# Hybrid layer of differential attention, mLSTM, cross-attention and squared-ReLU MLP

A Trainium2 kernel in raw Bass, and a series of changes to it. Each change is traced through the code, then its result is given.

The kernel runs one layer over 512 tokens of width 2048: a mixer with differential attention and an mLSTM, then cross-attention to a 256-row memory, then a chunked MLP. The large weights arrive in granules through four `raw` slots; the Activation and Vector engines split each into a high and a low part, and the PE multiplies both parts into the four `acc` banks, while the four `aux` banks serve transposes, scores and per-unit matmuls. The Pool engine builds the constants and turns sums of squares into reciprocal RMS values with `inv_rms`. Each engine runs its own instruction stream, and explicit semaphores order every hand-over. Many dependent instructions within the Pool, Activation or Vector engine are ordered by `Steps`, which increments an engine's own semaphore and waits for the new count.

## The inputs

The reference program's inputs, by name, type and shape:

~~~text
x: float32 [1, 512, 2048]
mem: float32 [1, 256, 2048]
norm_mix: float32 [1, 2048]
w_in: float32 [1, 2048, 10248]
b_igate: float32 [1, 4]
b_fgate: float32 [1, 4]
conv_w: float32 [1, 4, 1024]
conv_b: float32 [1, 1024]
lam_q1: float32 [1, 64]
lam_k1: float32 [1, 64]
lam_q2: float32 [1, 64]
lam_k2: float32 [1, 64]
attn_norm: float32 [1, 128]
mlstm_norm: float32 [1, 1024]
w_attn_br: float32 [1, 1024, 2048]
w_mlstm_br: float32 [1, 1024, 2048]
w_out: float32 [1, 2048, 2048]
norm_cross: float32 [1, 2048]
norm_mem: float32 [1, 2048]
w_cq: float32 [1, 2048, 512]
w_ckv: float32 [1, 2048, 1024]
w_co: float32 [1, 512, 2048]
norm_mlp: float32 [1, 2048]
w_up: float32 [1, 2048, 8192]
w_down: float32 [1, 8192, 2048]
norm_final: float32 [2048]
~~~

## The kernel

This version passes the check below. Parts that the changes do not touch are left out, as marked.

~~~python
import math
from contextlib import ExitStack
import numpy as np
import concourse.bass as bass
from concourse import mybir
F32 = mybir.dt.float32
F32R = mybir.dt.float32r
ACT = mybir.ActivationFunctionType
ALU = mybir.AluOpType
AX = mybir.AxisListType.X
P = 128
SEQ = 512
D = 2048
NT = SEQ // P
KD = D // P
MEM = 256
MT = MEM // P
HEADS = 8
QK = 64
MH = 4
MV = 256
CH = 4
CONV = 4
D_FF = 4 * D
EPS = 1e-6
LAM_INIT = 0.8 - 0.6 * math.exp(-0.3 * 0)
BLK = 512
GR = 4
FF_CHUNK = 1024
FF_TILES = FF_CHUNK // P
N_FF = D_FF // FF_CHUNK
MASKED = -1.0e30
C_Q, C_V, C_MQK, C_MV, C_MO = 0, 2048, 3072, 4096, 5120
C_IF, C_GATES = 6144, 6152
G_CKV, G_QK, G_V, G_GATE, G_MO, G_MQK, G_MV = 0, 8, 24, 32, 64, 72, 80
G_ABR, G_MBR, G_OUT, G_CQ, G_CO, G_FF = 88, 96, 104, 120, 124, 128
B_CKV, B_QK, B_V, B_GATE, B_MO, B_MQK, B_MV = 0, 2, 6, 8, 16, 18, 20
B_ABR, B_MBR, B_OUT, B_CQ, B_CROSS, B_CO, B_FF = 22, 26, 30, 34, 35, 36, 40
FF_GR = 2 * 4 + 4 * 2
FF_BLK = 6
def uses_before(blk, m):
    return blk - (1 if m >= 2 and blk >= 2 else 0)
def fulls_before(blk):
    if blk < 2:
        return 3 * blk
    return 3 * (blk - (1 if blk > B_CROSS else 0)) - 2
class Steps:
    def __init__(self, eng, sem):
        self.eng, self.sem, self.n, self.turn = eng, sem, 0, 0
    def __call__(self, ins):
        self.n += 1
        ins.then_inc(self.sem, 1)
        self.eng.wait_ge(self.sem, self.turn + self.n)
def hybrid_layer(nc, x, mem, norm_mix, w_in, b_igate, b_fgate, conv_w, conv_b, lam_q1, lam_k1, lam_q2, lam_k2,
                 attn_norm, mlstm_norm, w_attn_br, w_mlstm_br, w_out, norm_cross, norm_mem, w_cq, w_ckv, w_co,
                 norm_mlp, w_up, w_down, norm_final, out):
    ds = bass.ds
    KB = 1024
    NG = NT * MH
    def at(name, offset, shape, dt=F32):
        return nc.alloc_sbuf_tensor_at(name, shape, dt, offset=int(offset))
    cursor = [(nc.sbuf_base + 63) // 64 * 64]
    def const(name, shape, dt=F32):
        a = at(name, cursor[0], shape, dt)
        cursor[0] += (int(np.prod(shape[1:])) * 4 + 31) // 32 * 32
        return a
# ... lines 67 to 69 left out
    above = const("above", [P, P])
    alibi = const("alibi", [P, SEQ])
    vec = const("vec", [P, P])
    wif_raw = const("wif_raw", [P, KD, 2 * MH])
    wif_hi = const("wif_hi", [P, KD, 2 * MH], F32R)
    wif_lo = const("wif_lo", [P, KD, 2 * MH], F32R)
    bif = const("bif", [P, 2 * MH])
    lam_s = const("lam_s", [1, 4])
    neg_lam = const("neg_lam", [P, 1])
    half_neg = const("half_neg", [P, 8])
    gain_att = const("gain_att", [P, 1])
    ss_mem, var_mem, rs_mem = (const(f"{n}_mem", [P, MT]) for n in ("ss", "var", "rs"))
    ss_x, var_x, rs_x = (const(f"{n}_x", [P, NT]) for n in ("ss", "var", "rs"))
    neg_max, prob_sum, prob_inv, prob_max = (const(n, [P, 2]) for n in ("neg_max", "prob_sum", "prob_inv", "prob_max"))
    prob_scale = const("prob_scale", [P, 1])
    o_ms, o_var, o_rs = (const(n, [P, 1]) for n in ("o_ms", "o_var", "o_rs"))
    gif = const("gif", [P, NT, 2 * MH])
    gate_col = {n: const(f"g_{n}", [P, NG]) for n in
                ("logf", "neg_f", "abs_f", "exp_f", "ln_f", "b", "total", "u", "m_prev", "m_last", "m", "neg_m", "u_max")}
# ... lines 89 to 97 left out
    RAW = cursor[0]
    V_MIX, V_MEM, V_CROSS, V_MLP, V_TAP, V_CB, V_ATT, V_ML, N_VEC = 0, 16, 32, 48, 64, 96, 104, 105, 113
# ... lines 100 to 102 left out
    A = RAW + 64 * KB
# ... lines 104 to 113 left out
    R = A + 64 * KB
# ... lines 115 to 136 left out
    S = R2 + 32 * KB + 256
# ... lines 138 to 155 left out
    CK = S + 13 * KB
# ... lines 157 to 160 left out
    acc = [nc.alloc_psum_tensor(f"acc{m}", [P, BLK], F32) for m in range(4)]
    aux = [nc.alloc_psum_tensor(f"aux{m}", [P, BLK], F32) for m in range(4)]
    gates_dram = nc.dram_tensor("gates_scratch", [10, P, 4 * SEQ], F32).ap()
    sem = nc.alloc_semaphore
    vec_loaded, lam_loaded, if_loaded, fin_loaded, mo_loaded, x_again = (
        sem(n) for n in ("vec_loaded", "lam_loaded", "if_loaded", "fin_loaded", "mo_loaded", "x_again"))
# ... lines 167 to 180 left out
    qh_ready, scores_full, max_ready, probs_ready, mix_ready, mixT_full, mixT_ready = (
        sem(n) for n in ("qh_ready", "scores_full", "max_ready", "probs_ready", "mix_ready", "mixT_full", "mixT_ready"))
    att_full, att_ms, att_rs, att_scaled, attT_full, att_hi, att_lo = (
        sem(n) for n in ("att_full", "att_ms", "att_rs", "att_scaled", "attT_full", "att_hi", "att_lo"))
    wif_hi_ok, wif_lo_ok, if_full, abs_ready, soft_ready, logf_ready, cum_full, u_ready, uT_full, cm_ready, cm_full = (
        sem(n) for n in ("wif_hi_ok", "wif_lo_ok", "if_full", "abs_ready", "soft_ready", "logf_ready", "cum_full",
                         "u_ready", "uT_full", "cm_ready", "cm_full"))
    pack_ready, weight_ready, conv_first, silu_exp, mqk_ready, state_zero = (
        sem(n) for n in ("pack_ready", "weight_ready", "conv_first", "silu_exp", "mqk_ready", "state_zero"))
    diag_ready, dqk_full, e_ready, w_ready, n_full, c_full, c_ready = (
        sem(n) for n in ("diag_ready", "dqk_full", "e_ready", "w_ready", "n_full", "c_full", "c_ready"))
    inter_ready, den_ready, h_sq, h_rs_ok, h_ready, hT_full, hm_ready, hm_hi, hm_lo = (
        sem(n) for n in ("inter_ready", "den_ready", "h_sq", "h_rs_ok", "h_ready", "hT_full", "hm_ready", "hm_hi", "hm_lo"))
    ys_ready, y_hi, y_lo, x1_sq, c_stat, c_rs_ok, x1T_full, x1T_hi, x1T_lo = (
        sem(n) for n in ("ys_ready", "y_hi", "y_lo", "x1_sq", "c_stat", "c_rs_ok", "x1T_full", "x1T_hi", "x1T_lo"))
    cs_full, cmax_ready, cexp_ready, cprob_ready, cT_full, cT_act, cT_dve, co_full, co_hi, co_lo = (
        sem(n) for n in ("cs_full", "cmax_ready", "cexp_ready", "cprob_ready", "cT_full", "cT_act", "cT_dve",
                         "co_full", "co_hi", "co_lo"))
    x2_sq, x2T_full, x2T_hi, x2T_lo, relu_ready, hid_hi, hid_lo, x3_sq, f_stat, f_rs_ok, out_ready = (
        sem(n) for n in ("x2_sq", "x2T_full", "x2T_hi", "x2T_lo", "relu_ready", "hid_hi", "hid_lo", "x3_sq",
                         "f_stat", "f_rs_ok", "out_ready"))
    def wait_bank(eng, blk, m, n_last, turn=0, per=4, last_bank=3):
        if m < last_bank:
            eng.wait_ge(bank_full, turn * 3 + (fulls_before(blk) + m + 1))
        else:
            eng.wait_ge(granule_used, turn * per + (n_last + 1))
    def freed(blk, m, turn=0):
        return turn + (uses_before(blk, m) + 1)
# ... lines 209 to 211 left out
    def rows(w):
        return w[0].rearrange("(k p) n -> p k n", p=P)
    w_in_v, w_abr_v, w_mbr_v, w_out_v = rows(w_in), rows(w_attn_br), rows(w_mlstm_br), rows(w_out)
    w_cq_v, w_ckv_v, w_co_v, w_up_v, w_down_v = rows(w_cq), rows(w_ckv), rows(w_co), rows(w_up), rows(w_down)
    def cols(k, n=P):
        return slice(k * n, (k + 1) * n)
# ... lines 218 to 221 left out
        def load(n, slot, src, turn=0, per=0):
            if n >= 4:
                sp.wait_ge(lo_ready, turn * per + (n - 3))
            sp.dma_start(raw[slot][:], src).then_inc(raw_loaded[slot], 16)
# ... lines 226 to 244 left out
        def wide_blocks(w, first_granule, first_column, first, blocks):
            with sp.Fori(first, blocks) as i:
                for g in range(4):
                    load(first_granule + g, g, w[:, GR * g:GR * g + GR, ds(i * BLK + first_column, BLK)], turn=i, per=4)
# ... lines 249 to 254 left out
        def gate_tile(k):
            if 2 <= k < KD + 2:
                sp.wait_ge(bank_free[(k - 2) % 4], freed(B_ABR + (k - 2) // 4, (k - 2) % 4))
            elif k >= KD + 2:
                sp.wait_ge(ys_ready, k - 1 - KD)
            sp.dma_start(gate_in[k % 2][:], gates_dram[k // 4, :, cols(k % 4, SEQ)]).then_inc(gate_loaded[k % 2], 16)
# ... lines 261 to 299 left out
            sp.wait_ge(out_ready, t + 1)
            sp.dma_start(out_v[:, t, :], xs[:, t, :]).then_inc(out_stored, 16)
        sp.wait_ge(out_stored, NT * 16)
    @block.gpsimd
    def _(pool):
        step = Steps(pool, pool_step)
        step(nc.gpsimd.memset(ident[:], 0.0))
        nc.gpsimd.affine_select(out=ident[:], in_=ident[:], compare_op=ALU.not_equal, fill=1.0, base=0,
                                pattern=[[-1, P]], channel_multiplier=1).then_inc(pool_const, 1)
        step(nc.gpsimd.memset(half_neg[:], -0.5))
        nc.gpsimd.memset(ones[:], 1.0).then_inc(pool_const, 1)
        step(nc.gpsimd.memset(tri[:], 1.0))
        nc.gpsimd.affine_select(out=tri[:], in_=tri[:], compare_op=ALU.is_ge, fill=0.0, base=0,
                                pattern=[[1, P]], channel_multiplier=-1).then_inc(pool_const, 1)
        step(nc.gpsimd.memset(above[:], 0.0))
        nc.gpsimd.affine_select(out=above[:], in_=above[:], compare_op=ALU.is_ge, fill=MASKED, base=0,
                                pattern=[[1, P]], channel_multiplier=-1).then_inc(pool_const, 1)
        inv = int(QK ** 0.5)
        step(nc.gpsimd.iota(alibi[:], pattern=[[inv, SEQ]], base=-inv * (SEQ - P), channel_multiplier=-inv,
                            allow_small_or_imprecise_dtypes=True))
        nc.gpsimd.affine_select(out=alibi[:], in_=alibi[:], compare_op=ALU.is_ge, fill=MASKED, base=SEQ - P,
                                pattern=[[-1, SEQ]], channel_multiplier=1).then_inc(pool_const, 1)
        def inv_rms(out_ap, var, sums, width, done):
            step(nc.gpsimd.tensor_scalar(var, sums, 1.0 / width, EPS, ALU.mult, ALU.add))
            nc.gpsimd.tensor_tensor(out_ap, var, half_neg[:, 0:var.shape[1]], ALU.pow).then_inc(done, 1)
        for t in range(MT):
            pool.wait_ge(mem_ss, t + 1)
            inv_rms(rs_mem[:, t:t + 1], var_mem[:, t:t + 1], ss_mem[:, t:t + 1], D, mem_rs)
        for t in range(NT):
            pool.wait_ge(x_ss, t + 1)
            inv_rms(rs_x[:, t:t + 1], var_x[:, t:t + 1], ss_x[:, t:t + 1], D, x_rs)
        base = step.n
        with pool.Fori(0, HEADS * NT) as i:
            step.turn = i
            pool.wait_ge(att_ms, i + 1)
            pool.wait_ge(pool_const, 5)
            inv_rms(o_rs[:], o_var[:], o_ms[:], P, att_rs)
        step.turn, step.n = 0, base + HEADS * NT
        base = step.n
        with pool.Fori(0, NG) as i:
            step.turn = i
            pool.wait_ge(h_sq, i + 1)
            pool.wait_ge(pool_const, 5)
            inv_rms(h_rs[:], h_var[:], h_ms[:], MV, h_rs_ok)
        step.turn, step.n = 0, base + NG
        pool.wait_ge(c_stat, 1)
        inv_rms(c_rs[:], c_var[:], c_sum[:], D, c_rs_ok)
        pool.wait_ge(f_stat, 1)
        inv_rms(f_rs[:], f_var[:], f_sum[:], D, f_rs_ok)
    @block.scalar
    def _(act):
        step = Steps(act, act_step)
        def split(n, turn=0, per=0):
            act.wait_ge(raw_loaded[n % 4], turn * (per * 4) + (n // 4 + 1) * 16)
            if n >= 2:
                act.wait_ge(granule_used, turn * per + (n - 1))
            nc.scalar.activation(whi[n % 2][:], raw[n % 4][:], ACT.Copy).then_inc(hi_ready, 1)
        def evac(blk, m, n_last, dst, src, turn=0, last_bank=3):
            wait_bank(act, blk, m, n_last, turn, last_bank=last_bank)
            nc.scalar.activation(dst, src, ACT.Copy).then_inc(bank_free[m], 1)
        def transposed_hi(k, full, bank, dst, gain, done):
            act.wait_ge(full, k + 1)
            nc.scalar.activation(dst, bank, ACT.Identity, scale=vec[:, gain + k:gain + k + 1]).then_inc(done, 1)
        for t in range(MT):
            act.wait_ge(m_loaded[t], 16)
            nc.scalar.activation(mem_junk[t][:], mem_sb[:, t, :], ACT.Square, accum_out=ss_mem[:, t:t + 1]).then_inc(mem_ss, 1)
        act.wait_ge(vec_ready, 1)
        for k in range(KD):
            transposed_hi(k, memT_full, aux[k % 4][:, 0:MEM], memT_hi[:, k, :], V_MEM, memT_hi_ok)
        split(G_CKV)
        for g in range(4):
            act.wait_ge(x_loaded[g], 16)
            nc.scalar.activation(x_junk[g][:], xs[:, g, :], ACT.Square, accum_out=ss_x[:, g:g + 1]).then_inc(x_ss, 1)
            split(G_CKV + g + 1)
        act.wait_ge(lam_dots, 1)
        nc.scalar.activation(lam_s[0:1, 2:4], lam_s[0:1, 0:2], ACT.Exp).then_inc(lam_exp, 1)
        for m in range(4):
            evac(B_CKV, m, G_CKV + 3, ckT[:, m, :], acc[m][:, 0:MEM])
# ... lines 378 to 383 left out
        def plain_blocks(blk, n, count, dst):
            with act.Fori(0, count) as i:
                for g in range(4):
                    split(n + g + 1, i, 4)
                for m in range(4):
                    evac(blk, m, n + 3, dst(i, m), acc[m][:], turn=i)
# ... lines 390 to 392 left out
        def gate_evac(blk, m, n_last, turn):
            wait_bank(act, blk, m, n_last, turn)
            nc.scalar.activation(gate_out[:, m, :], acc[m][:], ACT.Tanh, scale=0.5).then_inc(bank_free[m], 1)
        def gate_store(blk, turn, first):
            act.wait_ge(bank_free[3], freed(blk, 3, turn))
            act.dma_start(gates_dram[ds(turn + first, 1)].rearrange("a p n -> p (a n)"),
                          gate_out[:].rearrange("p k t -> p (k t)")).then_inc(gate_stored, 16)
        def attention_head(h, first):
            for g in range(NT):
                n, done = (g + 1) * P, h * NT + (g + 1)
                act.wait_ge(max_ready, done)
                for mp in range(2):
                    ins = nc.scalar.activation(score[g % 2][:, mp, 0:n], score[g % 2][:, mp, 0:n], ACT.Exp,
# ... lines 406 to 409 left out
                if g == 3:
                    if not first:
                        act.wait_ge(gate_stored, h * 16)
                    gate_evac(B_GATE, 0, G_GATE + 3, h)
                act.wait_ge(mixT_full, done)
                nc.scalar.activation(wmixT[:, 0:n], aux[2][:, 0:n], ACT.Copy).then_inc(mixT_ready, 1)
                if g == 3:
                    gate_evac(B_GATE, 1, G_GATE + 3, h)
                act.wait_ge(att_full, done)
                nc.scalar.activation(junk[:, 0:P], aux[3][:, 0:P], ACT.Square, accum_out=o_ms[:]).then_inc(att_ms, 1)
                if g == 3:
                    gate_evac(B_GATE, 2, G_GATE + 3, h)
# ... lines 422 to 428 left out
        for j in range(2):
            for g in range(4):
                if (j, g) == (0, 0):
                    act.wait_ge(abs_ready, 1)
                    step(nc.scalar.activation(gate_col["exp_f"][:], gate_col["abs_f"][:], ACT.Exp, scale=-1.0))
                    nc.scalar.activation(gate_col["ln_f"][:], gate_col["exp_f"][:], ACT.Ln, bias=1.0).then_inc(soft_ready, 1)
                split(G_MO + 4 * j + g + 1)
                if j == 1:
                    for k in (2 * g, 2 * g + 1):
                        nc.scalar.activation(br_hi[:, k, :], aqT[:, k, :], ACT.Copy).then_inc(att_hi, 1)
            if j == 0:
                act.wait_ge(pack_ready, 1)
                nc.scalar.activation(weight[:], pack[:], ACT.Exp).then_inc(weight_ready, 1)
            act.wait_ge(gate_stored, (8 + j) * 16)
            for m in range(4):
                gate_evac(B_MO + j, m, G_MO + 4 * j + 3, 0)
            gate_store(B_MO + j, 0, 8 + j)
        def silu_exponential(k):
            act.wait_ge(bank_free[k % 4], freed(B_MQK + k // 4, k % 4))
            if k >= 2:
                act.wait_ge(mqk_ready, k - 1)
            nc.scalar.activation(sig_e[k % 2][:], mqkT[:, k, :], ACT.Exp, scale=-1.0).then_inc(silu_exp, 1)
        act.wait_ge(gate_stored, 10 * 16)
        for j in range(2):
            for g in range(4):
                split(G_MQK + 4 * j + g + 1)
                if j == 1:
                    silu_exponential(g)
            for m in range(4):
                k = 4 * j + m
                wait_bank(act, B_MQK + j, m, G_MQK + 4 * j + 3)
                nc.scalar.activation(mqkT[:, k, :], acc[m][:], ACT.Identity, scale=vec[:, V_TAP + 24 + k:V_TAP + 25 + k],
                                     bias=vec[:, V_CB + k:V_CB + k + 1]).then_inc(conv_first, 1)
        act.wait_ge(att_lo, HEADS)
        for j in range(2):
            for g in range(4):
# ... lines 465 to 470 left out
        def unit_first(u):
            act.wait_ge(dqk_full, u + 1)
            nc.scalar.activation(ew[:], aux[0][:, 0:P], ACT.Exp, bias=gate_col["u"][:, u:u + 1]).then_inc(e_ready, 1)
        def unit_second(u):
            act.wait_ge(n_full, u + 1)
            nc.scalar.activation(inter[:], aux[1][:, 0:MV + 1], ACT.Identity, scale=weight[:, 0, u:u + 1]).then_inc(inter_ready, 1)
            act.wait_ge(den_ready, u + 1)
            nc.scalar.activation(inter[:, 0:MV], num[:, 0:MV], ACT.Square, scale=den[:, 2:3],
                                 accum_out=h_ms[:]).then_inc(h_sq, 1)
        for g in range(8):
            unit_first(2 * g)
# ... lines 482 to 484 left out
            unit_second(2 * g + 1)
        act.wait_ge(hm_ready, 2 * NG)
        for k in range(KD // 2):
            nc.scalar.activation(br_hi[:, k, :], hmT[:, k, :], ACT.Copy).then_inc(hm_hi, 1)
# ... lines 489 to 494 left out
        def squares(blk, m, j, done, before, turn=0):
            act.wait_ge(bank_free[m], freed(blk, m, turn))
            if before is not None:
                act.wait_ge(done, before)
            nc.scalar.activation(junk[:], xs[:, m, cols(j, BLK)], ACT.Square, accum_out=x_sums[:, m, j:j + 1]).then_inc(done, 1)
# ... lines 500 to 510 left out
        def cross_exponentials(h):
            act.wait_ge(cmax_ready, h + 1)
            for t in range(NT):
                nc.scalar.activation(cprob[h % 2][:, t, :], aux[t // 2][:, cols(t % 2, MEM)], ACT.Exp,
                                     bias=c_nm[:, t:t + 1], scale=c_scale[:, t:t + 1],
                                     accum_out=c_den[:, t:t + 1]).then_inc(cexp_ready, 1)
# ... lines 517 to 524 left out
        def mlp_input_hi(j):
            for k in range(4 * j, 4 * j + 4):
                transposed_hi(k, x2T_full, aux[k % 4][:], act_hi[:, k, :], V_MLP, x2T_hi)
# ... lines 528 to 534 left out
        def hidden_hi(i, k):
            act.wait_ge(bank_free[k % 4], freed(B_FF + k // 4, k % 4, i * FF_BLK))
            nc.scalar.activation(br_hi[:, k, :], sq_t[k % 2][:], ACT.Copy).then_inc(hid_hi, 1)
# ... lines 538 to 560 left out
    def _(dve):
        step = Steps(dve, dve_step)
        def split(n, turn=0, per=0):
            dve.wait_ge(hi_ready, turn * per + (n + 1))
            nc.vector.tensor_tensor(wlo[n % 2][:], raw[n % 4][:], whi[n % 2][:].bitcast(F32), ALU.subtract).then_inc(lo_ready, 1)
        def transposed_lo(k, hi_ok, bank, dst, hi, gain, done):
            dve.wait_ge(hi_ok, k + 1)
            nc.vector.scalar_tensor_tensor(out=dst, in0=bank, scalar=vec[:, gain + k:gain + k + 1], in1=hi.bitcast(F32),
                                           op0=ALU.mult, op1=ALU.subtract).then_inc(done, 1)
        dve.wait_ge(vec_full, 1)
        nc.vector.tensor_copy(vec[:, 0:N_VEC], aux[3][:, 0:N_VEC]).then_inc(vec_ready, 1)
        dve.wait_ge(vec_ready, 1)
        nc.vector.tensor_scalar(gain_att[:], vec[:, V_ATT:V_ATT + 1], 1.0 - LAM_INIT, None, ALU.mult)
        for t in range(MT):
            dve.wait_ge(mem_rs, t + 1)
            nc.vector.tensor_scalar(mem_sb[:, t, :], mem_sb[:, t, :], rs_mem[:, t:t + 1], None, ALU.mult).then_inc(mem_scaled, 1)
        for k in range(KD):
            transposed_lo(k, memT_hi_ok, aux[k % 4][:, 0:MEM], memT_lo[:, k, :], memT_hi[:, k, :], V_MEM, memT_lo_ok)
# ... lines 579 to 582 left out
        for g in range(4):
            split(G_CKV + g + 1)
            dve.wait_ge(x_rs, g + 1)
            nc.vector.tensor_scalar(xs[:, g, :], xs[:, g, :], rs_x[:, g:g + 1], None, ALU.mult).then_inc(x_scaled, 1)
        dve.wait_ge(lam_exp, 1)
        step(nc.vector.tensor_tensor(lam_s[0:1, 0:1], lam_s[0:1, 3:4], lam_s[0:1, 2:3], ALU.subtract))
        nc.vector.tensor_scalar(lam_s[0:1, 1:2], lam_s[0:1, 0:1], -LAM_INIT, None, ALU.add).then_inc(lam_val, 1)
        for g in range(4):
            for k in range(4 * g, 4 * g + 4):
                transposed_lo(k, xT_hi_ok, aux[k % 4][:], act_lo[:, k, :], act_hi[:, k, :], V_MIX, xT_lo_ok)
            split(G_CKV + 5 + g)
        dve.wait_ge(lam_full, 1)
        nc.vector.tensor_copy(neg_lam[:], aux[0][:, 0:1])
        with dve.Fori(0, 6) as i:
            for g in range(4):
                split(G_QK + g + 1, i, 4)
        dve.wait_ge(pool_const, 5)
        base = step.n
        def attention_output(h, g):
            dve.wait_ge(att_rs, h * NT + (g + 1))
            nc.vector.tensor_scalar(o_sb[:], aux[3][:, 0:P], o_rs[:], None, ALU.mult).then_inc(att_scaled, 1)
        def attention_transposed(h, g):
            dve.wait_ge(attT_full, h * NT + (g + 1))
            nc.vector.tensor_scalar(aqT[:, ds(h, 1), cols(g)].rearrange("p a t -> p (a t)"), aux[3][:, P:2 * P], gain_att[:],
                                    None, ALU.mult)
        steps_per_head = 1 + NT * 4
        with dve.Fori(0, HEADS) as h:
            step.turn = h * steps_per_head
            step(nc.vector.tensor_scalar(alibi[:], alibi[:], 0.5, None, ALU.mult))
            nc.vector.tensor_copy(kh[:], akT[:, ds(h, 1), :].rearrange("p a t -> p (a t)"))
            nc.vector.tensor_copy(qh[:], aqT[:, ds(h, 1), :].rearrange("p a t -> p (a t)")).then_inc(qh_ready, 1)
            for g in range(NT):
                n, done = (g + 1) * P, h * NT + (g + 1)
                dve.wait_ge(scores_full, done)
                dve.wait_ge(pool_const, 5)
                nc.vector.tensor_tensor_reduce(out=score[g % 2][:, 0, 0:n], in0=aux[0][:, 0:n],
                                                in1=alibi[:, SEQ - n:SEQ], scale=1.0, scalar=-3.0e38, op0=ALU.add,
                                                op1=ALU.max, accum_out=prob_max[:, 0:1])
                step(nc.vector.tensor_tensor_reduce(out=score[g % 2][:, 1, 0:n], in0=aux[1][:, 0:n],
                                                    in1=alibi[:, SEQ - n:SEQ], scale=1.0, scalar=-3.0e38, op0=ALU.add,
                                                    op1=ALU.max, accum_out=prob_max[:, 1:2]))
                nc.vector.tensor_scalar(neg_max[:], prob_max[:], -(QK ** -0.5), None, ALU.mult).then_inc(max_ready, 1)
                if g == 1:
                    attention_transposed(h, 0)
                dve.wait_ge(probs_ready, done)
                step(nc.vector.reciprocal(prob_inv[:], prob_sum[:]))
                step(nc.vector.tensor_tensor(prob_scale[:], prob_inv[:, 1:2], neg_lam[:], ALU.mult))
                step(nc.vector.tensor_scalar(score[g % 2][:, 1, 0:n], score[g % 2][:, 1, 0:n], prob_scale[:], None, ALU.mult))
                nc.vector.scalar_tensor_tensor(out=wmix[:, 0:n], in0=score[g % 2][:, 0, 0:n], scalar=prob_inv[:, 0:1],
                                               in1=score[g % 2][:, 1, 0:n], op0=ALU.mult, op1=ALU.add).then_inc(mix_ready, 1)
                split(G_GATE + g + 1, h, 4)
                attention_output(h, g)
# ... lines 635 to 641 left out
        def by_tile(c):
            return c[:].rearrange("p (t h) -> p t h", h=MH)
        def gates_a():
            dve.wait_ge(if_full, 1)
            for t in range(NT):
                ins = nc.vector.tensor_tensor(gif[:, t, :], aux[0][:, cols(t, 2 * MH)], bif[:], ALU.add)
            step(ins)
            f = gif[:, :, MH:2 * MH]
            step(nc.vector.tensor_scalar(by_tile(col["neg_f"]), f, -1.0, None, ALU.mult))
            nc.vector.tensor_tensor(by_tile(col["abs_f"]), by_tile(col["neg_f"]), f, ALU.max).then_inc(abs_ready, 1)
        def gates_b():
            dve.wait_ge(soft_ready, 1)
            nc.vector.scalar_tensor_tensor(out=by_tile(col["logf"]), in0=gif[:, :, MH:2 * MH], scalar=0.0,
                                           in1=by_tile(col["ln_f"]), op0=ALU.min, op1=ALU.subtract).then_inc(logf_ready, 1)
        def gates_c():
            dve.wait_ge(cum_full, 1)
            step(nc.vector.tensor_copy(col["b"][:], aux[1][:, 0:NG]))
            step(nc.vector.tensor_copy(col["total"][:], aux[1][:, NG:2 * NG]))
            nc.vector.tensor_tensor(by_tile(col["u"]), gif[:, :, 0:MH], by_tile(col["b"]), ALU.subtract).then_inc(u_ready, 1)
        def gates_d():
            dve.wait_ge(uT_full, 1)
            step(nc.vector.tensor_copy(uT[:], aux[2][0:NG, 0:P]))
            step(nc.vector.tensor_tensor_scan(cmT[:], uT[:], uT[:], -3.0e38, ALU.max, ALU.max))
            nc.vector.tensor_scalar(diag_cm[:], ident[0:NG, 0:NG], cmT[:, P - 1:P], None, ALU.mult).then_inc(cm_ready, 1)
        def gates_e():
            dve.wait_ge(cm_full, 1)
# ... lines 668 to 696 left out
        def silu(k):
            e = sig_e[k % 2]
            dve.wait_ge(silu_exp, k + 1)
            step(nc.vector.tensor_scalar(e[:], e[:], 1.0, None, ALU.add))
            step(nc.vector.reciprocal(e[:], e[:]))
            nc.vector.scalar_tensor_tensor(out=mqkT[:, k, :], in0=mqkT[:, k, :], scalar=1.0 if k < MH else P ** -0.5,
                                           in1=e[:], op0=ALU.mult, op1=ALU.mult).then_inc(mqk_ready, 1)
# ... lines 704 to 721 left out
        nc.vector.memset(state[:], 0.0)
        nc.vector.memset(vaug[:, :, :, MV:MV + 1], 1.0).then_inc(state_zero, 1)
        for g in range(8):
            split(G_MV + g + 1)
            if g < 4:
                silu(4 + g)
        def unit_diag(u):
            nc.vector.tensor_scalar(diag[:], ident[:], col["neg_m"][:, u:u + 1], None, ALU.mult).then_inc(diag_ready, 1)
        def unit_first(u):
            dve.wait_ge(dqk_full, u + 1)
            if u + 1 < NG:
                unit_diag(u + 1)
            dve.wait_ge(e_ready, u + 1)
            nc.vector.tensor_scalar(kw[:], aux[0][:, 2 * P:3 * P], weight[:, 2, u:u + 1], None, ALU.mult)
            nc.vector.tensor_tensor(ew[:], ew[:], aux[0][:, P:2 * P], ALU.mult).then_inc(w_ready, 1)
        def unit_second(u):
            h = u % MH
            dve.wait_ge(inter_ready, u + 1)
            step(nc.vector.tensor_tensor(num[:], inter[:], aux[2][:, 0:MV + 1], ALU.add))
            step(nc.vector.scalar_tensor_tensor(out=den[:, 0:1], in0=num[:, MV:MV + 1], scalar=-1.0, in1=num[:, MV:MV + 1],
                                                op0=ALU.mult, op1=ALU.max))
            step(nc.vector.tensor_scalar(den[:, 1:2], den[:, 0:1], weight[:, 1, u:u + 1], None, ALU.max))
            nc.vector.reciprocal(den[:, 2:3], den[:, 1:2]).then_inc(den_ready, 1)
            dve.wait_ge(c_full, u + 1)
            nc.vector.scalar_tensor_tensor(out=state[:, h, :], in0=state[:, h, :], scalar=weight[:, 3, u:u + 1],
                                           in1=aux[3][:, 0:MV + 1], op0=ALU.mult, op1=ALU.add).then_inc(c_ready, 1)
            dve.wait_ge(h_rs_ok, u + 1)
            step(nc.vector.tensor_scalar(den[:, 3:4], den[:, 2:3], h_rs[:], None, ALU.mult))
            nc.vector.tensor_scalar(num[:, 0:MV], num[:, 0:MV], den[:, 3:4], None, ALU.mult).then_inc(h_ready, 1)
        def unit_output(u):
            c, h = divmod(u, MH)
            dve.wait_ge(hT_full, u + 1)
            for v, bank in ((0, aux[0]), (1, aux[3])):
                k = 2 * h + v
                nc.vector.scalar_tensor_tensor(out=hmT[:, k, cols(c)], in0=bank[:, 3 * P:4 * P],
                                               scalar=vec[:, V_ML + k:V_ML + k + 1], in1=moT[:, k, cols(c)],
                                               op0=ALU.mult, op1=ALU.mult).then_inc(hm_ready, 1)
        def attention_part(j, m):
            k = 4 * j + m
            dve.wait_ge(gate_loaded[k % 2], (k // 2 + 1) * 16)
            wait_bank(dve, B_ABR + j, m, G_ABR + 2 * j + 1)
            nc.vector.scalar_tensor_tensor(out=y1T[:, k, :], in0=gate_in[k % 2][:], scalar=1.0, in1=acc[m][:],
                                           op0=ALU.add, op1=ALU.mult).then_inc(bank_free[m], 1)
        dve.wait_ge(weight_ready, 1)
        unit_diag(0)
        dve.wait_ge(mo_loaded, 16)
        nc.vector.tensor_scalar(moT[:], moT[:], 0.5, 0.5, ALU.mult, ALU.add).then_inc(dve_step, 1)
        step.n += 1
        for g in range(8):
# ... lines 771 to 823 left out
        def cross_max(h):
            for half in range(2):
                dve.wait_ge(cs_full, 2 * h + half + 1)
                step(nc.vector.reduce_max(c_max[:, cols(half, 2)], aux[half][:].rearrange("p (t k) -> p t k", t=2), AX))
            nc.vector.tensor_tensor(c_nm[:], c_max[:], c_neg[:], ALU.mult).then_inc(cmax_ready, 1)
# ... lines 829 to 841 left out
        def mlp_input_lo(j):
            for k in range(4 * j, 4 * j + 4):
                transposed_lo(k, x2T_hi, aux[k % 4][:], act_lo[:, k, :], act_hi[:, k, :], V_MLP, x2T_lo)
        for j in range(4):
# ... lines 846 to 848 left out
            for m in range(4):
                wait_bank(dve, B_CO + j, m, G_CO + j)
                nc.vector.tensor_tensor(xs[:, m, cols(j, BLK)], acc[m][:], xs[:, m, cols(j, BLK)], ALU.add).then_inc(bank_free[m], 1)
        mlp_input_lo(3)
        dve.wait_ge(x2_sq, 16)
        step(nc.vector.reduce_sum(m_sum[:], x_sums[:], AX))
        step(nc.vector.tensor_scalar(m_var[:], m_sum[:], 1.0 / D, EPS, ALU.mult, ALU.add))
        step(nc.vector.reciprocal(m_inv[:], m_var[:]))
        def hidden_lo(i, k):
            dve.wait_ge(hid_hi, i * FF_TILES + (k + 1))
            nc.vector.tensor_tensor(br_lo[:, k, :], sq_t[k % 2][:], br_hi[:, k, :].bitcast(F32), ALU.subtract).then_inc(hid_lo, 1)
        def ff_chunk(i, last=False):
            for j in range(2):
                for g in range(4):
                    split(G_FF + 4 * j + g + 1, i, FF_GR)
                for k in range(4 * j, 4 * j + 4):
                    if k >= 2:
                        dve.wait_ge(hid_lo, i * FF_TILES + (k - 1))
                    dve.wait_ge(relu_ready, i * FF_TILES + (k + 1))
                    nc.vector.tensor_tensor(sq_t[k % 2][:], relu_t[k % 2][:], acc[k % 4][:], ALU.mult).then_inc(bank_free[k % 4], 1)
                    if k % 4:
                        hidden_lo(i, k - 1)
                hidden_lo(i, 4 * j + 3)
            for j in range(4):
                for g in range(2):
                    if not (last and (j, g) == (3, 1)):
                        split(G_FF + 8 + 2 * j + g + 1, i, FF_GR)
                for m in range(4):
# ... lines 877 to 880 left out
                    nc.vector.scalar_tensor_tensor(out=xs[:, m, cols(j, BLK)], in0=acc[m][:], scalar=m_inv[:, m:m + 1],
                                                   in1=xs[:, m, cols(j, BLK)], op0=ALU.mult, op1=ALU.add).then_inc(bank_free[m], 1)
        with dve.Fori(0, N_FF - 1) as i:
            ff_chunk(i)
# ... lines 885 to 893 left out
    def _(pe):
        def product(blk, n, granules, operands, turn=0, blk_per=1, n_per=0, banks=4, width=BLK, hooks=None, inputs=None):
            hooks = hooks or {}
            for g in range(granules):
# ... lines 898 to 920 left out
        def features(a_hi, a_lo):
            return lambda m, k, s, i: (whi[s][:, i, cols(m)], wlo[s][:, i, cols(m)], a_hi[:, k, :], a_lo[:, k, :])
        def tokens(a_hi, a_lo):
            return lambda m, k, s, i: (a_hi[:, k, cols(m)], a_lo[:, k, cols(m)], whi[s][:, i, :], wlo[s][:, i, :])
        def transposes(src, tiles, k, full):
            for t in range(tiles):
                ins = nc.tensor.transpose(aux[k % 4][:, cols(t)], src[:, t, cols(k)], ident[:])
            ins.then_inc(full, 1)
# ... lines 929 to 938 left out
        def memory_input(g):
            pe.wait_ge(memT_hi_ok, GR * g + GR)
            pe.wait_ge(memT_lo_ok, GR * g + GR)
        product(B_CKV, G_CKV, 4, features(memT_hi, memT_lo), width=MEM, inputs=memory_input)
        def mixer_input(k):
            def piece():
                pe.wait_ge(x_scaled, NT)
                if k >= 4:
                    pe.wait_ge(xT_hi_ok, k - 3)
                    pe.wait_ge(xT_lo_ok, k - 3)
                transposes(xs, NT, k, xT_full)
            return piece
# ... lines 951 to 962 left out
        def head_pieces(h):
            def scores(g):
                def piece():
                    n = (g + 1) * P
                    if g == 0:
                        pe.wait_ge(qh_ready, h + 1)
                    for mp in range(2):
                        half = slice(mp * QK, (mp + 1) * QK)
                        ins = nc.tensor.matmul(aux[mp][:, 0:n], qh[half, cols(g)], kh[half, 0:n], start=True, stop=True)
                    ins.then_inc(scores_full, 1)
                return piece
            def mix_transposes(g):
                def piece():
                    pe.wait_ge(mix_ready, h * NT + (g + 1))
                    for t in range(g + 1):
                        ins = nc.tensor.transpose(aux[2][:, cols(t)], wmix[:, cols(t)], ident[:])
                    ins.then_inc(mixT_full, 1)
                return piece
            def values(g):
                def piece():
                    pe.wait_ge(mixT_ready, h * NT + (g + 1))
                    for t in range(g + 1):
                        ins = nc.tensor.matmul(aux[3][:, 0:P], wmixT[:, cols(t)], av[:, t, ds(h * P, P)],
                                               start=t == 0, stop=t == g)
                    ins.then_inc(att_full, 1)
                return piece
            def output_transpose(g):
                def piece():
                    pe.wait_ge(att_scaled, h * NT + (g + 1))
                    nc.tensor.transpose(aux[3][:, P:2 * P], o_sb[:], ident[:]).then_inc(attT_full, 1)
                return piece
            hooks = {(0, 1): [scores(0)], (0, 3): [mix_transposes(0)], (0, 4): [values(0)], (1, 1): [output_transpose(0)]}
# ... lines 995 to 1011 left out
        def cumulate():
            pe.wait_ge(logf_ready, 1)
            pe.wait_ge(pool_const, 5)
            nc.tensor.matmul(aux[1][:, 0:NG], tri[:], gate_col["logf"][:], start=True, stop=True)
            nc.tensor.matmul(aux[1][:, NG:2 * NG], ones[:], gate_col["logf"][:], start=True, stop=True).then_inc(cum_full, 1)
        def u_transpose():
            pe.wait_ge(u_ready, 1)
            nc.tensor.transpose(aux[2][0:NG, 0:P], gate_col["u"][:], ident[:]).then_inc(uT_full, 1)
        def maxima():
            pe.wait_ge(cm_ready, 1)
            nc.tensor.matmul(aux[2][:, P:P + NG], ones[0:NG, :], diag_cm[:], start=True, stop=True)
            nc.tensor.transpose(aux[2][:, P + NG:P + 2 * NG], cmT[:], ident[0:NG, 0:NG]).then_inc(cm_full, 1)
        product(B_MO, G_MO, 4, features(*mixer), hooks={(0, 2): [cumulate], (1, 1): [u_transpose], (2, 1): [maxima]})
        product(B_MO + 1, G_MO + 4, 4, features(*mixer))
        with pe.Fori(0, 2) as i:
            product(B_MQK, G_MQK, 4, features(*mixer), turn=i, n_per=4)
        with pe.Fori(0, 2) as i:
            product(B_MV, G_MV, 4, tokens(*mixer), turn=i, n_per=4)
        def unit_inner(u):
            c, h = divmod(u, MH)
            def piece():
                pe.wait_ge(diag_ready, u + 1)
                if u >= 2:
                    pe.wait_ge(hm_ready, 2 * (u - 1))
                q, k = mqkT[:, h, cols(c)], mqkT[:, MH + h, cols(c)]
                nc.tensor.matmul(aux[0][:, 0:P], ones[:], diag[:], start=True, stop=False)
                nc.tensor.matmul(aux[0][:, 0:P], ident[:], above[:], start=False, stop=True)
                nc.tensor.matmul(aux[0][:, P:2 * P], k, q, start=True, stop=True)
                nc.tensor.transpose(aux[0][:, 2 * P:3 * P], k, ident[:]).then_inc(dqk_full, 1)
            return piece
        def unit_outer(u):
            c, h = divmod(u, MH)
            def piece():
                if u >= MH:
                    pe.wait_ge(c_ready, u - MH + 1)
                nc.tensor.matmul(aux[1][:, 0:MV + 1], mqkT[:, h, cols(c)], state[:, h, :], start=True, stop=True)
                pe.wait_ge(w_ready, u + 1)
                nc.tensor.matmul(aux[2][:, 0:MV + 1], ew[:], vaug[:, c, h, :], start=True, stop=True).then_inc(n_full, 1)
                if u:
                    pe.wait_ge(hm_ready, 2 * u)
                nc.tensor.matmul(aux[3][:, 0:MV + 1], kw[:], vaug[:, c, h, :], start=True, stop=True).then_inc(c_full, 1)
            return piece
        def unit_transposes(u):
            def piece():
                pe.wait_ge(h_ready, u + 1)
                pe.wait_ge(w_ready, min(u + 2, NG))
                nc.tensor.transpose(aux[0][:, 3 * P:4 * P], num[:, 0:P], ident[:])
                nc.tensor.transpose(aux[3][:, 3 * P:4 * P], num[:, P:2 * P], ident[:]).then_inc(hT_full, 1)
            return piece
        pe.wait_ge(mqk_ready, 2 * MH)
        pe.wait_ge(state_zero, 1)
        pe.wait_ge(bank_free[3], freed(B_MV + 1, 3))
        pe.wait_ge(att_hi, HEADS)
        pe.wait_ge(att_lo, HEADS)
        for j in range(4):
            hooks = {}
# ... lines 1068 to 1076 left out
        def waits(hi, lo, turn=0, per=0):
            def inputs(g):
                pe.wait_ge(hi, turn * per + GR * (g + 1))
                pe.wait_ge(lo, turn * per + GR * (g + 1))
            return inputs
# ... lines 1082 to 1085 left out
        def residual_transposes(k, blk, full, hi, lo):
            def piece():
                for m in range(4):
                    pe.wait_ge(bank_free[m], freed(blk + k // 4, m))
                if k >= 4:
                    pe.wait_ge(hi, k - 3)
                    pe.wait_ge(lo, k - 3)
                transposes(xs, NT, k, full)
            return piece
        def x1_tile(k):
            return residual_transposes(k, B_OUT, x1T_full, x1T_hi, x1T_lo)
# ... lines 1097 to 1101 left out
        def cross_scores(h):
            if h == 0:
                for m in range(4):
                    pe.wait_ge(bank_free[m], freed(B_CQ, m))
                pe.wait_ge(x1T_lo, KD)
            else:
                pe.wait_ge(cexp_ready, NT * h)
            for t in range(NT):
                ins = nc.tensor.matmul(aux[t // 2][:, cols(t % 2, MEM)], cqT[:, h, cols(t)], ckT[:, h, :], start=True, stop=True)
                if t % 2:
                    ins.then_inc(cs_full, 1)
# ... lines 1113 to 1125 left out
        def x2_tile(k):
            return residual_transposes(k, B_CO, x2T_full, x2T_hi, x2T_lo)
# ... lines 1128 to 1142 left out
_INS = ["x", "mem", "norm_mix", "w_in", "b_igate", "b_fgate", "conv_w", "conv_b", "lam_q1", "lam_k1", "lam_q2", "lam_k2",
        "attn_norm", "mlstm_norm", "w_attn_br", "w_mlstm_br", "w_out", "norm_cross", "norm_mem", "w_cq", "w_ckv", "w_co",
        "norm_mlp", "w_up", "w_down", "norm_final"]
def kernel(**inputs):
# ... lines 1147 to 1150 left out
    for name in _INS:
        a = np.ascontiguousarray(inputs[name])
        arrays[f"in_{name}"] = a
        args.append(nc.dram_tensor(f"in_{name}", a.shape, mybir.dt.from_np(a.dtype), kind="ExternalInput").ap())
    args.append(nc.dram_tensor("out_0", (1, SEQ, D), F32, kind="ExternalOutput").ap())
# ... lines 1156 to 1159 left out
~~~

## The check

Each version is built for the chip and then run in the instruction-level simulator with its race detector on. The run must end, and the outputs must be finite and agree with the reference within bounds. A version can fail by a data race (a PSUM bank conflict among them), a semaphore race, a deadlock, NaN or inf, wrong values, a read of memory that it has not written, or a refusal by the build. The simulator fills memory that was never written with NaN and refuses most reads of bytes that still belong to an earlier tile.

## Change 1, to the kernel above

~~~diff
--- before.py
+++ after.py
@@ -76,6 +76,9 @@
     bif = const("bif", [P, 2 * MH])
     lam_s = const("lam_s", [1, 4])
     neg_lam = const("neg_lam", [P, 1])
+    turn_mark = const("turn_mark", [P, 1])
+    eps_att = const("eps_att", [P, 1])
+    eps_ml = const("eps_ml", [P, 1])
     half_neg = const("half_neg", [P, 8])
     gain_att = const("gain_att", [P, 1])
     ss_mem, var_mem, rs_mem = (const(f"{n}_mem", [P, MT]) for n in ("ss", "var", "rs"))
@@ -306,6 +309,8 @@
         step(nc.gpsimd.memset(ident[:], 0.0))
         nc.gpsimd.affine_select(out=ident[:], in_=ident[:], compare_op=ALU.not_equal, fill=1.0, base=0,
                                 pattern=[[-1, P]], channel_multiplier=1).then_inc(pool_const, 1)
+        nc.gpsimd.memset(eps_att[:], P * EPS)
+        nc.gpsimd.memset(eps_ml[:], MV * EPS)
         step(nc.gpsimd.memset(half_neg[:], -0.5))
         nc.gpsimd.memset(ones[:], 1.0).then_inc(pool_const, 1)
         step(nc.gpsimd.memset(tri[:], 1.0))
@@ -328,20 +333,16 @@
         for t in range(NT):
             pool.wait_ge(x_ss, t + 1)
             inv_rms(rs_x[:, t:t + 1], var_x[:, t:t + 1], ss_x[:, t:t + 1], D, x_rs)
-        base = step.n
-        with pool.Fori(0, HEADS * NT) as i:
-            step.turn = i
-            pool.wait_ge(att_ms, i + 1)
-            pool.wait_ge(pool_const, 5)
-            inv_rms(o_rs[:], o_var[:], o_ms[:], P, att_rs)
-        step.turn, step.n = 0, base + HEADS * NT
-        base = step.n
-        with pool.Fori(0, NG) as i:
-            step.turn = i
-            pool.wait_ge(h_sq, i + 1)
-            pool.wait_ge(pool_const, 5)
-            inv_rms(h_rs[:], h_var[:], h_ms[:], MV, h_rs_ok)
-        step.turn, step.n = 0, base + NG
+        def inv_rms_loop(turns, sums, eps, var, out_ap, ready, done):
+            base = step.n
+            with pool.Fori(0, turns) as i:
+                step.turn = i
+                pool.wait_ge(ready, i + 1)
+                step(nc.gpsimd.tensor_tensor(var[:], sums[:], eps[:], ALU.add))
+                nc.gpsimd.tensor_tensor(out_ap[:], var[:], half_neg[:, 0:1], ALU.pow).then_inc(done, 1)
+            step.turn, step.n = 0, base + turns
+        inv_rms_loop(HEADS * NT, o_ms, eps_att, o_var, o_rs, att_ms, att_rs)
+        inv_rms_loop(NG, h_ms, eps_ml, h_var, h_rs, h_sq, h_rs_ok)
         pool.wait_ge(c_stat, 1)
         inv_rms(c_rs[:], c_var[:], c_sum[:], D, c_rs_ok)
         pool.wait_ge(f_stat, 1)
@@ -614,7 +615,7 @@
             for g in range(NT):
                 n, done = (g + 1) * P, h * NT + (g + 1)
                 dve.wait_ge(scores_full, done)
-                dve.wait_ge(pool_const, 5)
+                nc.vector.memset(turn_mark[:], 0.0)
                 nc.vector.tensor_tensor_reduce(out=score[g % 2][:, 0, 0:n], in0=aux[0][:, 0:n],
                                                 in1=alibi[:, SEQ - n:SEQ], scale=1.0, scalar=-3.0e38, op0=ALU.add,
                                                 op1=ALU.max, accum_out=prob_max[:, 0:1])
@@ -746,7 +747,7 @@
             nc.vector.scalar_tensor_tensor(out=state[:, h, :], in0=state[:, h, :], scalar=weight[:, 3, u:u + 1],
                                            in1=aux[3][:, 0:MV + 1], op0=ALU.mult, op1=ALU.add).then_inc(c_ready, 1)
             dve.wait_ge(h_rs_ok, u + 1)
-            step(nc.vector.tensor_scalar(den[:, 3:4], den[:, 2:3], h_rs[:], None, ALU.mult))
+            step(nc.vector.tensor_scalar(den[:, 3:4], den[:, 2:3], h_rs[:], MV ** 0.5, ALU.mult, ALU.mult))
             nc.vector.tensor_scalar(num[:, 0:MV], num[:, 0:MV], den[:, 3:4], None, ALU.mult).then_inc(h_ready, 1)
         def unit_output(u):
             c, h = divmod(u, MH)
~~~

The change computes `o_rs` and `h_rs` from undivided sums plus scaled epsilons in `inv_rms_loop`, multiplies `den[:, 3:4]` by `MV ** 0.5`, and replaces a `pool_const` wait with a memset. Two things are to be checked: whether `eps_att` and `eps_ml` are written before `inv_rms_loop` reads them, and whether each consumer of `o_rs` and `h_rs` applies the root of the width.

The memsets of `eps_att` and `eps_ml` stand on Pool ahead of `step(nc.gpsimd.memset(half_neg[:], -0.5))`, long before `inv_rms_loop`. The Trainium skill's GPSIMD page says that core k serves partitions 16k to 16k+15 of every instruction and takes up the next as it finishes its share. Each partition of these `[P, 1]` tiles is written and read by one core in order, and several `step` waits lie between. The epsilons hold 128 and 256 times `EPS` when read. The new memset writes only `turn_mark`, and `dve.wait_ge(pool_const, 5)` still stands ahead of `base = step.n`.

In the loop, `var` is the undivided sum plus width times `EPS`. Its power -0.5 is the reciprocal RMS divided by the root of the width. For `h_rs` that lacks 16, and the line for `den[:, 3:4]` multiplies by `MV ** 0.5`, so this norm is whole.

For `o_rs` the value lacks sqrt(128), about 11.31. Its consumer reads `nc.vector.tensor_scalar(o_sb[:], aux[3][:, 0:P], o_rs[:], None, ALU.mult)`, with no second factor. `o_sb`, and `aqT` after it, come out 11.31 times too small.

Verdict: it gives wrong values.

Result: the version gave wrong values.

~~~text
output 0 (1, 512, 2048): relative error 1.139e+00 (under 2e-2 is asked for); farthest at (0, 472, 1254): 16.377822875976562 for -27.811031341552734
~~~

## Change 2, to the kernel above

~~~diff
--- before.py
+++ after.py
@@ -76,6 +76,9 @@
     bif = const("bif", [P, 2 * MH])
     lam_s = const("lam_s", [1, 4])
     neg_lam = const("neg_lam", [P, 1])
+    turn_mark = const("turn_mark", [P, 1])
+    eps_att = const("eps_att", [P, 1])
+    eps_ml = const("eps_ml", [P, 1])
     half_neg = const("half_neg", [P, 8])
     gain_att = const("gain_att", [P, 1])
     ss_mem, var_mem, rs_mem = (const(f"{n}_mem", [P, MT]) for n in ("ss", "var", "rs"))
@@ -306,6 +309,8 @@
         step(nc.gpsimd.memset(ident[:], 0.0))
         nc.gpsimd.affine_select(out=ident[:], in_=ident[:], compare_op=ALU.not_equal, fill=1.0, base=0,
                                 pattern=[[-1, P]], channel_multiplier=1).then_inc(pool_const, 1)
+        nc.gpsimd.memset(eps_att[:], P * EPS)
+        nc.gpsimd.memset(eps_ml[:], MV * EPS)
         step(nc.gpsimd.memset(half_neg[:], -0.5))
         nc.gpsimd.memset(ones[:], 1.0).then_inc(pool_const, 1)
         step(nc.gpsimd.memset(tri[:], 1.0))
@@ -328,20 +333,16 @@
         for t in range(NT):
             pool.wait_ge(x_ss, t + 1)
             inv_rms(rs_x[:, t:t + 1], var_x[:, t:t + 1], ss_x[:, t:t + 1], D, x_rs)
-        base = step.n
-        with pool.Fori(0, HEADS * NT) as i:
-            step.turn = i
-            pool.wait_ge(att_ms, i + 1)
-            pool.wait_ge(pool_const, 5)
-            inv_rms(o_rs[:], o_var[:], o_ms[:], P, att_rs)
-        step.turn, step.n = 0, base + HEADS * NT
-        base = step.n
-        with pool.Fori(0, NG) as i:
-            step.turn = i
-            pool.wait_ge(h_sq, i + 1)
-            pool.wait_ge(pool_const, 5)
-            inv_rms(h_rs[:], h_var[:], h_ms[:], MV, h_rs_ok)
-        step.turn, step.n = 0, base + NG
+        def inv_rms_loop(turns, sums, eps, var, out_ap, ready, done):
+            base = step.n
+            with pool.Fori(0, turns) as i:
+                step.turn = i
+                pool.wait_ge(ready, i + 1)
+                step(nc.gpsimd.tensor_tensor(var[:], sums[:], eps[:], ALU.add))
+                nc.gpsimd.tensor_tensor(out_ap[:], var[:], half_neg[:, 0:1], ALU.pow).then_inc(done, 1)
+            step.turn, step.n = 0, base + turns
+        inv_rms_loop(HEADS * NT, o_ms, eps_att, o_var, o_rs, att_ms, att_rs)
+        inv_rms_loop(NG, h_ms, eps_ml, h_var, h_rs, h_sq, h_rs_ok)
         pool.wait_ge(c_stat, 1)
         inv_rms(c_rs[:], c_var[:], c_sum[:], D, c_rs_ok)
         pool.wait_ge(f_stat, 1)
@@ -614,7 +615,7 @@
             for g in range(NT):
                 n, done = (g + 1) * P, h * NT + (g + 1)
                 dve.wait_ge(scores_full, done)
-                dve.wait_ge(pool_const, 5)
+                nc.vector.memset(turn_mark[:], 0.0)
                 nc.vector.tensor_tensor_reduce(out=score[g % 2][:, 0, 0:n], in0=aux[0][:, 0:n],
                                                 in1=alibi[:, SEQ - n:SEQ], scale=1.0, scalar=-3.0e38, op0=ALU.add,
                                                 op1=ALU.max, accum_out=prob_max[:, 0:1])
~~~

The change computes `o_rs` and `h_rs` in `inv_rms_loop` from undivided sums plus the constants `eps_att` and `eps_ml`, and replaces a `pool_const` wait with a memset of `turn_mark`. Two things are to be checked: whether `o_sb` and `num` are still scaled by the reciprocal RMS, and whether the memsets of `eps_att` and `eps_ml` are ordered before the reads in `inv_rms_loop`.

`o_ms` is the sum of 128 squares and `h_ms` the sum of 256. The old `inv_rms` multiplied by `1.0 / width`; the new loop only adds `eps`, which is the width times `EPS`, and raises to -0.5. The result is 1/sqrt(width × (mean + EPS)), the reciprocal RMS divided by the root of the width. The consumers are unchanged: the line that writes `o_sb` multiplies by `o_rs[:]` with `None` as second operand, and the line that writes `den[:, 3:4]` does the same with `h_rs[:]`. So `o_sb` is sqrt(128), about 11.31, times too small, and `num` is 16 times too small.

The memsets of `eps_att` and `eps_ml` precede `step(nc.gpsimd.memset(half_neg[:], -0.5))` on Pool. Every partition of a `[P, 1]` tile belongs to one Q7 core, which takes its shares in order, and later `step` waits come before the loop. The epsilons are right when read.

The small `o_sb` passes through `gain_att` into `aqT`, and the small `num` through `unit_output` into `hmT`. Both mixer branches carry the wrong scale, so the output values are wrong.

Verdict: it gives wrong values.

Result: the version gave wrong values.

~~~text
output 0 (1, 512, 2048): relative error 1.241e+00 (under 2e-2 is asked for); farthest at (0, 49, 1053): 27.41562271118164 for -19.672128677368164
~~~

## Change 3, to the kernel above

~~~diff
--- before.py
+++ after.py
@@ -605,7 +605,7 @@
             dve.wait_ge(attT_full, h * NT + (g + 1))
             nc.vector.tensor_scalar(aqT[:, ds(h, 1), cols(g)].rearrange("p a t -> p (a t)"), aux[3][:, P:2 * P], gain_att[:],
                                     None, ALU.mult)
-        steps_per_head = 1 + NT * 4
+        steps_per_head = 1 + NT * 5
         with dve.Fori(0, HEADS) as h:
             step.turn = h * steps_per_head
             step(nc.vector.tensor_scalar(alibi[:], alibi[:], 0.5, None, ALU.mult))
@@ -614,10 +614,9 @@
             for g in range(NT):
                 n, done = (g + 1) * P, h * NT + (g + 1)
                 dve.wait_ge(scores_full, done)
-                dve.wait_ge(pool_const, 5)
-                nc.vector.tensor_tensor_reduce(out=score[g % 2][:, 0, 0:n], in0=aux[0][:, 0:n],
-                                                in1=alibi[:, SEQ - n:SEQ], scale=1.0, scalar=-3.0e38, op0=ALU.add,
-                                                op1=ALU.max, accum_out=prob_max[:, 0:1])
+                step(nc.vector.tensor_tensor_reduce(out=score[g % 2][:, 0, 0:n], in0=aux[0][:, 0:n],
+                                                    in1=alibi[:, SEQ - n:SEQ], scale=1.0, scalar=-3.0e38, op0=ALU.add,
+                                                    op1=ALU.max, accum_out=prob_max[:, 0:1]))
                 step(nc.vector.tensor_tensor_reduce(out=score[g % 2][:, 1, 0:n], in0=aux[1][:, 0:n],
                                                     in1=alibi[:, SEQ - n:SEQ], scale=1.0, scalar=-3.0e38, op0=ALU.add,
                                                     op1=ALU.max, accum_out=prob_max[:, 1:2]))
~~~

The change wraps the first `tensor_tensor_reduce` of each attention tile in `step`, drops the `pool_const` wait before it, and raises `steps_per_head` to `1 + NT * 5`. Two things are to be checked: whether `steps_per_head` equals the number of `step` calls in one turn of the loop, and whether `alibi` is still ordered after its Pool writes by another wait.

One turn of the `h` loop takes one `step` for halving `alibi`. Each of the four tiles then takes one for each of the two `tensor_tensor_reduce` lines, one for `reciprocal`, one for `prob_scale` and one for scaling `score[g % 2][:, 1, 0:n]`. That is 1 + 4 × 5 = 21, and `1 + NT * 5` is 21. `step.turn = h * steps_per_head` thus shifts the waits of turn `h` by exactly the increments of the turns before it. The added wait is for the increment of the instruction just issued on the same engine, so it depends on no other engine.

`alibi` is written on Pool by `iota` and `affine_select`, and the latter carries the fifth increment of `pool_const`. The Vector stream still holds `dve.wait_ge(pool_const, 5)` ahead of `base = step.n`, before the loop. `pool_const` only rises, so the wait inside the loop repeated a condition already met. The halving of `alibi` is itself in a `step`, so both reduces read the halved values, and `neg_max` follows both maxima.

Verdict: it passes the check.

Result: the version passed the check.
